# A change to a kernel

A Trainium2 kernel in raw Bass. Each change is traced through the code before it is run; then its result is given, and at the end why.

## The inputs

From the reference program:

~~~python
D_MODEL = 1024
BATCH = 1
SEQ = 256
DEPTH = 2
N_A_LAYERS = DEPTH // 2
N_B_LAYERS = DEPTH - N_A_LAYERS
QB = 128
DA_HEAD_DIM = 64
DA_HEADS = D_MODEL // (2 * DA_HEAD_DIM)
DA_QK = DA_HEADS * 2 * DA_HEAD_DIM
DA_V = DA_HEADS * 2 * DA_HEAD_DIM
DA_IN = 2 * DA_QK + DA_V + DA_V
LAMBDA_INIT = tuple(0.8 - 0.6 * math.exp(-0.3 * l) for l in range(N_A_LAYERS))
SB_HEAD_DIM = 64
SB_HEADS = D_MODEL // SB_HEAD_DIM
SB_W = SB_HEADS * SB_HEAD_DIM
SB_IN = SB_W + SB_W
ROPE_THETA = 500000.0
ROT_DIM = DA_HEAD_DIM // 4
RMS_EPS = 1e-6
N_AB_LAYERS = (DEPTH + 1) // 2
N_C_LAYERS = DEPTH // 2
M_HEADS = 4
M_QK_DIM = 64
M_V_DIM = 128
M_CHUNK = 64
GATE_SOFTCAP = 15.0
G_HEADS = 4
G_K_DIM = 128
G_V_DIM = 128
G_CHUNK = 64
SHORT_CONV = 4
C_HEADS = 8
C_K_DIM = D_MODEL // C_HEADS
C_V_DIM = D_MODEL // C_HEADS
C_CHUNK = 32
D_FF = 2816
FFN_CONV = 3
EPS = 1e-6
M_QK = M_HEADS * M_QK_DIM
M_V = M_HEADS * M_V_DIM
G_QK = G_HEADS * G_K_DIM
G_V = G_HEADS * G_V_DIM
def setup_inputs(seed=0):
    out = dict(first_inputs(seed))
    for name, value in second_inputs(seed + 1).items():
        if name != "x":
            out[name + "_2"] = value
    return out
def setup_inputs(seed=0):
    import zlib
    import numpy as np
    out = dict(_drawn_inputs(seed))
    spreads = {}
    factors = {'a_q_norm': 3.567,
     'a_k_norm': 3.083,
     'a_lk2': 8.0,
     'a_subln': 2.781,
     'kv_norm': 4.094,
     'b_norm': 3.904,
     'norm_gains_2': 3.275,
     'ab_m_norm_2': 8.0,
     'ab_g_a_log_2': 8.0,
     'ab_g_dt_bias_2': 3.098,
     'ab_g_norm_2': 8.0,
     'c_lb_logits_2': 8.0,
     'c_norm_2': 8.0,
     'ffn_conv_b_2': 8.0}
    for name, (base, spread) in spreads.items():
        noise = np.random.default_rng([zlib.crc32(name.encode()), seed]).standard_normal(out[name].shape)
        drawn = base * np.exp(spread * noise) if base else spread * noise
        out[name] = __import__('jax').numpy.asarray(drawn.astype(out[name].dtype))
    for name, factor in factors.items():
        out[name] = (out[name] * factor).astype(out[name].dtype)
    return out
~~~

## The kernel

This version passes the check below. Parts that the changes do not touch are left out, as marked.

~~~python
import itertools
import math
import numpy as np
import concourse.bass as bass
from concourse import mybir
F32 = mybir.dt.float32
F32R = mybir.dt.float32r
I32 = mybir.dt.int32
ALU = mybir.AluOpType
ACT = mybir.ActivationFunctionType
AX = mybir.AxisListType
P = 128
D = 1024
S = 256
ST = S // P
KT = D // P
NC = 512
EPS = 1e-6
# ... lines 19 to 22 left out
FT = D_FF // P
# ... lines 24 to 35 left out
def _rows():
# ... lines 37 to 44 left out
    for l in range(2):
        for i, name in enumerate(("tap0", "tap1", "tap2", "bias")):
# ... lines 47 to 49 left out
def _const():
    at = 0
    for name, n in [("causal_neg", P), ("cos", ST * ROT // 2), ("sin", ST * ROT // 2), ("upper", P),
                    ("after", P), ("sb_neg", P), ("neg_ones", P), ("ones", P), ("sb_bias", P), ("stack", 16),
# ... lines 54 to 60 left out
def constant_table():
# ... lines 62 to 70 left out
    put("ones", 1.0)
# ... lines 72 to 139 left out
def weight_pieces(a):
    pieces = []
    def quarter(w, col, i):
        pieces.append(w[i * PK * P:(i + 1) * PK * P, col:col + NC].reshape(PK, P, NC).transpose(1, 0, 2))
    def chunks(w, first, n):
        for c in range(n):
            for i in range(4):
                quarter(w, first + c * NC, i)
    def out(w, order=A_OUT):
        for c, i in order:
            quarter(w, c * NC, i)
# ... lines 151 to 188 left out
        self.queue, self.done, self.value = queue, nc.alloc_semaphore(f"{name}_done"), {}
# ... lines 190 to 192 left out
    def mark(self, *step):
        self.count += 1
        if step:
            self.value[step] = self.count
        return 1
    def also(self, *step):
        self.value[step] = self.count
    def wait_ge(self, other, *step):
        value = other.value.get(step, 1)
        if self.met.get(other.done.name, 0) < value:
            self.met[other.done.name] = value
            self.q.wait_ge(other.done, value)
def build(nc, a, out):
# ... lines 206 to 218 left out
    big = sb("big", 4 * ST * D)
# ... lines 220 to 238 left out
    psum = nc.alloc_psum_tensor("psum", [P, 8, NC], F32)
    def c_(name, lo=0, hi=None):
        at, n = CONST[name]
        return const[:, at + lo:at + (n if hi is None else hi)]
# ... lines 243 to 245 left out
    def view(buf, at, *dims):
        n = 1
        for d in dims:
            n *= d
        v = buf[:, at:at + n]
        if len(dims) == 1:
            return v
        names = "abcd"[:len(dims)]
        return v.rearrange(f"p ({' '.join(names)}) -> p {' '.join(names)}",
                           **{m: d for m, d in zip(names[1:], dims[1:])})
# ... lines 256 to 277 left out
    def act_hi():
# ... lines 279 to 285 left out
        act.q.activation(w_hi[i % SPLIT][:, :], raw[i % RAW][:, :], ACT.Copy).then_inc(act.done, act.mark("hi", i))
    def dve_lo():
        i = dve.turn
        dve.turn += 1
        if i >= n_pieces:
            return
        dve.wait_ge(act, "hi", i)
        dve.q.tensor_tensor(w_lo[i % SPLIT][:, :], raw[i % RAW][:, :], w_hi[i % SPLIT][:, :].bitcast(F32),
                            ALU.subtract).then_inc(dve.done, dve.mark("lo", i))
# ... lines 295 to 299 left out
    def mm(o, lhs, rhs, start=True, stop=True, loose=False):
        kw = {"skip_group_check": True} if loose else {}
        return pe.q.matmul(o, lhs, rhs, start=start, stop=stop, **kw)
# ... lines 303 to 307 left out
    def tr(o, src, n=P):
        return pe.q.transpose(o, src, ident[0:n, 0:n])
# ... lines 310 to 354 left out
    def token_products(n, i, t, src_t, bank):
        hi, lo = (view(w[n % SPLIT], 0, PK, NC) for w in (w_hi, w_lo))
        for kk in range(PK):
            k = i * PK + kk
            last = mm3(psum[:, bank, :], [v[:, k, t * P:(t + 1) * P] for v in src_t], (hi[:, kk, :], lo[:, kk, :]),
# ... lines 360 to 371 left out
    def act_token_half(name, c, dst, pair, norm=None):
        act.wait_ge(pe, "half0", name, c)
        scale = 1.0
        if norm:
            act.wait_ge(act, "rstd", norm, 0)
            scale = norm_rstd[norm][0]
        act.q.activation(dst[:, 0], psum[:, 2 * pair, :], ACT.Copy, scale=scale).then_inc(
# ... lines 379 to 387 left out
    def act_feature_half(name, c, dst, pair, scale=1.0):
        act.wait_ge(pe, "half0", name, c)
        act.q.activation(dst[:, 0:2, :], psum[:, 2 * pair, :].rearrange("p (f t) -> p f t", f=2), ACT.Copy,
                         scale=scale).then_inc(act.done, act.mark("ev", name, c))
    def dve_feature_half(name, c, dst, pair, scale=1.0):
        dve.wait_ge(pe, "half1", name, c)
        dve.q.tensor_scalar(dst[:, 2:4, :], psum[:, 2 * pair + 1, :].rearrange("p (f t) -> p f t", f=2), scale, None,
# ... lines 395 to 397 left out
    eps1, eps4, eps64 = tiny(1), tiny(1), tiny(1)
    def act_rstd(sums, n, dst, *step, eps=eps1):
        act.wait_ge(pool, "eps")
        act.q.activation(dst, sums, ACT.Ln, scale=1.0 / n, bias=eps).then_inc(act.done, act.mark("ln", *step))
        act.wait_ge(act, "ln", *step)
        act.q.activation(dst, dst, ACT.Exp, scale=-0.5).then_inc(act.done, act.mark("rstd", *step))
# ... lines 404 to 424 left out
    def pe_rms_row(name, bank, *free):
# ... lines 426 to 428 left out
        for t in range(ST):
            last = mm(psum[:, bank, t * P:(t + 1) * P], c_("ones"), rms_diag[:, t, :])
        last.then_inc(pe.done, pe.mark("rms_row", name))
    def dve_rms_row(name, bank):
        dve.wait_ge(pe, "rms_row", name)
        dve.q.tensor_copy(rms_row, psum[:, bank, 0:S]).then_inc(dve.done, dve.mark("rms_row", name))
    def dve_feature_rms(name, c, dst, pair, scale, norm):
        dve.wait_ge(dve, "rms_row", norm)
        for b in range(2):
            dve.wait_ge(pe, f"half{b}", name, c)
            dve.q.scalar_tensor_tensor(dst[:, 2 * b:2 * b + 2, :],
                                       psum[:, 2 * pair + b, :].rearrange("p (f t) -> p f t", f=2), scale,
                                       rms_row.unsqueeze(1).broadcast_to([P, 2, S]), ALU.mult, ALU.mult).then_inc(
                dve.done, dve.mark(EV[b], name, c))
    def pe_feature(name, src, kk, ready, bank=None):
        b = 4 + kk if bank is None else bank
        for step in ready:
            pe.wait_ge(*step)
        for j in range(2):
            for t in range(ST):
                last = tr(psum[:, b, (j * ST + t) * P:(j * ST + t + 1) * P],
# ... lines 450 to 453 left out
    def act_first_features(name, dst, gain):
        act.wait_ge(pe, "turned", name, 0)
        for k in range(2):
            act.q.activation(dst[0][:, k, :], x_turned(k), ACT.Copy, scale=gain(k)).then_inc(
# ... lines 458 to 464 left out
    def act_feature(name, kk, dsts, turned=None, bank=None):
        b = 4 + kk if bank is None else bank
        act.wait_ge(pe, "turned", turned or name, kk)
        for (hi, lo), gain in dsts:
            for j in range(2):
                last = act.q.activation(hi[:, 2 * kk + j, :], psum[:, b, j * S:(j + 1) * S], ACT.Copy,
                                        scale=gain(2 * kk + j) if gain else 1.0)
        last.then_inc(act.done, act.mark("hi", name, kk))
    def dve_feature(name, kk, dsts, bank=None):
        b = 4 + kk if bank is None else bank
# ... lines 475 to 566 left out
    def act_first_hi(half):
        act.q.wait_ge(arrived[0] if half else in_half, 16)
        cs = slice(half * NC, (half + 1) * NC)
        act.q.activation(w_hi[0][:, cs], raw[0][:, cs], ACT.Copy).then_inc(act.done, act.mark("first_hi", half))
# ... lines 571 to 612 left out
    def pool_start():
        pool.q.memset(warm, 1.0).then_inc(pool.done, pool.mark("warm"))
        pool.q.memset(eps1, EPS)
        pool.q.memset(eps4, 4 * EPS)
        pool.q.memset(eps64, DA_DIM * EPS).then_inc(pool.done, pool.mark("eps"))
# ... lines 618 to 652 left out
    proj = view(big, 0, ST, 4 * D)
# ... lines 654 to 689 left out
    def act_a_gates(c):
        for b in range(2):
            act.wait_ge(pe, f"half{b}", "A", c)
            act.q.activation(a_chunk(c)[:, b], psum[:, b, :], ACT.Silu, scale=norm_rstd["na"][b]).then_inc(
# ... lines 694 to 711 left out
    def pe_a_turn(c):
# ... lines 713 to 719 left out
        for t in range(ST):
            for j in range(4):
                last = tr(psum[:, b + t, j * P:(j + 1) * P], a_chunk(c)[:, t, j * P:(j + 1) * P])
# ... lines 723 to 735 left out
    def act_a_turned(c):
        act.wait_ge(pe, "A.turned", c)
        act.q.activation(a_feat(c)[:, :, 0:P], b4(A_TURN_BANK[c]), ACT.Copy, scale=qk_col[:, c % 2:c % 2 + 1]).then_inc(
# ... lines 739 to 782 left out
    def pe_a_mixed(h):
# ... lines 784 to 791 left out
        for j in range(3):
            last = tr(bt[:, j * P:(j + 1) * P], mixed[h % 2][:, j * P:(j + 1) * P])
# ... lines 794 to 807 left out
    def act_a_mixed(h):
# ... lines 809 to 811 left out
        act.q.activation(mixed_t[h % 2], bt[:, 0:3 * P], ACT.Copy).then_inc(act.done, act.mark("A.mixT", h))
    def act_a_probs(h):
# ... lines 814 to 817 left out
        for t in range(ST):
            for c in range(2):
                g = 2 * (h % 4) + c
                last = act.q.activation(probs[z][:, c, tile_cols[t]], sc[:, c, tile_cols[t]], ACT.Exp,
                                        bias=peak[z][:, t, c:c + 1], scale=qk_rstd[:, 2 * (h // 4), t, g:g + 1],
# ... lines 823 to 932 left out
    def act_a():
# ... lines 934 to 940 left out
        act.q.activation(ident_r[:, :], ident, ACT.Copy)
        act.q.activation(causal_r[:, :], c_("causal_neg"), ACT.Copy).then_inc(act.done, act.mark("A.causal"))
# ... lines 943 to 1016 left out
    def dve_a_parameters():
# ... lines 1018 to 1021 left out
        for i, (name, half) in enumerate((("cos", 0), ("sin", 1), ("sin", 0), ("cos", 1))):
            last = dve.q.tensor_tensor(
                turns[:, :, i], c_(name).rearrange("p (t d) -> p t d", t=ST).unsqueeze(1).broadcast_to([P, 2, ST, 8]),
# ... lines 1025 to 1117 left out
    bv_tok, b_gate = view(big, 0, ST, D), view(big, ST * D, KT, S)
    bo_t, by_t = view(big, 2 * ST * D, KT, S), normed[:, :, :].rearrange("p t (j s) -> p (t j) s", s=S)
# ... lines 1120 to 1137 left out
    def pe_b_quarter(n):
        if n < 16:
# ... lines 1140 to 1142 left out
            pe.also("B.quarter", n)
# ... lines 1144 to 1180 left out
    def pe_b_value(hp):
        i, bank = hp % 2, 2 + hp % 2
# ... lines 1183 to 1188 left out
        for c, r, vh in heads:
            mm(psum[r, bank, 0:S], bv_tok[:, 0, vh], stick[i][:, c, 0:S], True, False, True)
        for c, r, vh in heads:
            last = mm(psum[r, bank, P:S], bv_tok[:, 1, vh], stick[i][:, c, S:384], False, True, True)
# ... lines 1193 to 1196 left out
    def act_yb(kk):
        act.wait_ge(dve, "B.gated", YB_PART[kk])
        act.wait_ge(pe, "B.quarter", 12 + kk)
        act.q.activation(u2_t[0][:, yb_tiles(kk), :], by_t[:, yb_tiles(kk), :], ACT.Copy).then_inc(
# ... lines 1201 to 1206 left out
    def act_b_soft(hp):
# ... lines 1208 to 1213 left out
        act.q.activation(work[i], work[i], ACT.Exp, scale=-1.0).then_inc(act.done, act.mark("B.exp", hp))
        act.wait_ge(act, "B.exp", hp)
        act.q.activation(work[i], work[i], ACT.Ln, bias=1.0).then_inc(act.done, act.mark("B.ln", hp))
    def act_b_neg():
        act.q.wait_ge(in_const, 16)
        act.q.activation(sb_neg_r[:, :], c_("sb_neg"), ACT.Copy)
        act.q.activation(neg_ones_r[:, :], c_("neg_ones"), ACT.Copy)
        act.q.activation(sb_bias_r[:, :], c_("sb_bias"), ACT.Copy).then_inc(act.done, act.mark("B.neg"))
# ... lines 1222 to 1387 left out
                    dve_feature("nb2", 2, NB2)
                    dve_feature("nb2", 3, NB2)
                    dve_rms_row("nb", 2)
            dve_feature_rms("B", c, b_features(c), c % 2, b_scale(c), "nb")
            if c == 0:
                dve_lower_bounds()
        for n in b_quarters(0):
            dve_b_quarter(n)
        dve_b_plus(0)
        dve_b_soft(0)
        for n in b_quarters(1):
            dve_b_quarter(n)
        for step in range(2, HP + 1):
            if step >= 3:
                dve_b_out(step - 3)
            dve_b_plus(step - 1)
            dve_b_soft(step - 1)
            dve_b_quarter(6 + step)
            if step == 7:
                dve_b_gated(0)
        dve_b_out(6)
        dve_b_quarter(15)
        dve_yb(0)
        dve_yb(1)
        dve_feature_rms("B", 7, b_gates(7), 0, 1.0, "nb")
        dve_b_out(7)
        dve_b_gated(1)
        dve_b_gated(2)
        dve_lo()
        dve_lo()
        dve_yb(2)
        dve_yb(3)
        dve_lo()
        dve_gate_w()
        for _ in range(3):
            dve_lo()
        dve_add("Bo", 0)
        dve_lo()
        dve_feature("n00", 0, N00)
        dve_feature("n00", 1, N00)
        dve_lo()
        dve_add("Bo", 1)
    cv = feat
    v1 = view(big, 0, ST, M_HEADS, P + 1)
    o_gate = view(big, 1032, ST, NC)
    g_gate = view(big, 2056, ST, NC)
# ... lines 1434 to 1439 stand in the diff
    sq_qk = [normed[:, i, :].rearrange("p (f s) -> p f s", s=S) for i in range(2)]
    taps_out = sq_qk
    ym = normed
    gu, gu_f = view(scr, 0, 4, ST, P), view(scr, 0, 2, NC)
    kd, state = view(scr, 0, 4, P), view(scr, 512, 4, P)
    dg = view(scr, 1024, 8, P)
    attn = view(scr, 2048, 8, P)
    at_ = view(scr, 3072, 8, P)
    at_near, at_far = view(scr, 4096, 8, HB), view(scr, 4608, 8, HB)
    cm = [view(scr, 5120 + i * 512, 8, HB) for i in range(2)]
    v_new, rhs = view(scr, 4096, ST, 4, P), view(scr, 5120, ST, 4, P)
    xb = view(scr, 6144, 2, 2, 4, HB)
    o_raw = view(scr, 6144, ST, 4, P)
    xt = view(scr, 7168, 8, P)
    yy = view(scr, 8192, 8, HB)
    g_sq = view(scr, 8192, ST, 4, P)
    gq, gk, gv = cv[:, 4:8, :], cv[:, 8:12, :], cv[:, 12:16, :]
    g_tok, th = tiny(ST, 16), tiny(ST, 8)
    f_soft, a_pos, a_s, a_s2, a_log1, beta, gate, u_tok, a_tok, enm = [tiny(ST, 4) for _ in range(10)]
    ln_rk, rk, b_rk, eps_q = [tiny(ST, 4) for _ in range(4)]
    ea, eg, b_eg = tiny(4), tiny(4), tiny(4)
    den, nd = tiny(ST, 4), tiny(ST, 4)
    half_rstd = tiny(ST)
    id4 = ident.unsqueeze(1).broadcast_to([P, 4, P])
    LAST = len(LEVELS) - 1
    K_, Q_, V_, M_ = range(4)
    AB_PAIR = (0, 1, 0, 1, 0, 1, 1)
    def quad(buf, q):
        return buf[:, 4 * q:4 * q + 4, :]
    def b4(b):
        return psum[:, b, :].rearrange("p (j n) -> p j n", n=P)
    def level_mask(i):
        return c_("levels", i * HB, (i + 1) * HB)
    def row_bcast(rows_of, h, dst):
        rows = slice(64 * (h // 2), 64 * (h // 2) + 2)
        return mm(dst, c_("select", h * P, (h + 1) * P)[rows, :], rows_of[rows, :])
    HEAD_ROWS = 66
    def head_rows_out(bank, t, tokens):
        for at in (0, 64):
            last = mm(psum[at:at + 2, bank, t * P:(t + 1) * P], tokens[:, t, at // 32:at // 32 + 2], ident)
        return last
    def tok_heads(v):
        return v.rearrange("p (t h) -> p t h", t=ST)
    def over_heads(v):
        return v.unsqueeze(2).broadcast_to([P, 4, P])
    def ab_evicted(c):
# ... lines 1486 to 1491 left out
    def act_gate_w():
        act.q.wait_ge(in_gate_w, 16)
        act.wait_ge(dve, "B.gated", 2)
        act.q.activation(gate_both[:, :, 0, :], gate_w[:, :, :], ACT.Copy).then_inc(act.done, act.mark("AB.gate_w"))
# ... lines 1496 to 1511 left out
    def pe_gate_tokens():
        pe.wait_ge(dve, "AB.g_row")
        for t in range(ST):
            last = mm(psum[:, 5, t * 16:(t + 1) * 16], g_row[0:32, t * P:(t + 1) * P], c_("stack")[0:32, :])
# ... lines 1516 to 1524 left out
    def act_gates():
        act.wait_ge(dve, "AB.g_tok")
        act.q.preload_act_table_set("silu_and_others")
        act.q.activation(th, g_tok[:, :, 0:8], ACT.Tanh, scale=1.0 / 15.0).then_inc(act.done, act.mark("AB.tanh"))
        act.q.preload_act_table_set("natural_log_exp_and_others")
        act.wait_ge(act, "AB.tanh")
        act.q.activation(f_soft, th[:, :, 4:8], ACT.Exp, scale=-15.0).then_inc(act.done, act.mark("AB.f_exp"))
        act.q.activation(a_pos, g_tok[:, :, 8:12], ACT.Abs).then_inc(act.done, act.mark("AB.a_abs"))
        act.q.activation(beta, g_tok[:, :, 12:16], ACT.Exp, scale=-1.0).then_inc(act.done, act.mark("AB.b_exp"))
        act.wait_ge(act, "AB.a_abs")
        act.q.activation(a_pos, a_pos, ACT.Exp, scale=-1.0).then_inc(act.done, act.mark("AB.a_exp"))
# ... lines 1536 to 1538 left out
        act.q.activation(f_soft, f_soft, ACT.Ln, bias=1.0).then_inc(act.done, act.mark("AB.f_ln"))
# ... lines 1540 to 1570 left out
    def pe_u():
        pe.wait_ge(act, "AB.f_ln")
        pe.wait_ge(dve, "AB.g_row")
        mm(psum[:, 4, 0:4], c_("upper"), f_soft[:, 0, :])
        mm(psum[:, 4, 4:8], c_("ones"), f_soft[:, 0, :], True, False)
        mm(psum[:, 4, 4:8], c_("upper"), f_soft[:, 1, :], False, True).then_inc(pe.done, pe.mark("AB.u"))
    def dve_u():
        dve.wait_ge(pe, "AB.u")
        dve.q.tensor_copy(u_tok, tok_heads(psum[:, 4, 0:8])).then_inc(dve.done, dve.mark("AB.u"))
# ... lines 1580 to 1588 left out
    def dve_c_row():
        dve.wait_ge(pe, "AB.a_rows")
        dve.q.tensor_tensor_scan(c_row[0:HEAD_ROWS, :], c_("ones")[0:HEAD_ROWS, 0:1].broadcast_to([HEAD_ROWS, S]),
                                 psum[0:HEAD_ROWS, 5, 0:S], 0.0,
                                 ALU.mult, ALU.max).then_inc(dve.done, dve.mark("AB.c_row"))
    def pe_c_tokens():
        pe.wait_ge(dve, "AB.c_row")
        for t in range(ST):
            last = tr(psum[:, 4, t * P:t * P + HEAD_ROWS], c_row[0:HEAD_ROWS, t * P:(t + 1) * P], HEAD_ROWS)
# ... lines 1598 to 1606 left out
    CONV = {K_: (8, "conv_g", 12, 4), Q_: (4, "conv_g", 12, 0), V_: (12, "conv_g", 12, 8), M_: (0, "conv_m", 4, 0)}
# ... lines 1608 to 1612 left out
    def act_tap3(c):
        tiles, taps, stride, base = CONV[c]
        act.wait_ge(dve, "ev", "AB", c)
        for f in range(4):
            act.q.activation(cv[:, tiles + f, :], raw_cv[c % 2][:, f, :], ACT.Copy,
                             scale=col(taps, 3 * stride + base + f)).then_inc(act.done, act.mark("tap3", c, f))
    def dve_taps_of(c, fs):
        tiles, taps, stride, base = CONV[c]
        for tap in (2, 1, 0):
            back = 3 - tap
            for f in fs:
                if tap == 2:
                    dve.wait_ge(act, "tap3", c, f)
                else:
                    dve.wait_ge(dve, "tap", c, tap + 1, f)
                dst = cv[:, tiles + f, :]
                dve.q.scalar_tensor_tensor(dst[:, back:], raw_cv[c % 2][:, f, 0:S - back],
                                           col(taps, tap * stride + base + f), dst[:, back:], ALU.mult,
                                           ALU.add).then_inc(dve.done, dve.mark("tap", c, tap, f))
        dve.also("conv", c)
    def act_v_product(n):
        tiles, taps, stride, base = CONV[V_]
        if n < 2:
            act.wait_ge(pe, "AB.ss", n)
            act.wait_ge(act, "AB.sq", n)
        else:
            act.wait_ge(pool, "AB.add", 0)
        for f in range(4):
            last = act.q.activation(taps_out[n % 2][:, f, :], raw_cv[0][:, f, :], ACT.Copy,
                                    scale=col(taps, (2 - n) * stride + base + f))
        last.then_inc(act.done, act.mark("AB.product", n))
    def pool_v_add(n):
        pool.wait_ge(act, "AB.product", n)
        pool.wait_ge(act, "tap3", V_, 3)
        if n:
            pool.wait_ge(pool, "AB.add", n - 1)
        dst = gv[:, :, n + 1:]
        pool.q.tensor_tensor(dst, dst, taps_out[n % 2][:, :, 0:S - n - 1], ALU.add).then_inc(
            pool.done, pool.mark("AB.add", n))
        if n == 2:
            pool.also("conv", V_)
    def act_conv_silu(c):
        tiles = CONV[c][0]
        act.wait_ge(pool if c == V_ else dve, "conv", c)
        act.q.activation(cv[:, tiles:tiles + 4, :], cv[:, tiles:tiles + 4, :], ACT.Silu).then_inc(
            act.done, act.mark("cv", c))
    def act_sq(c):
        act.wait_ge(act, "cv", c)
        act.wait_ge(act, "square", "n00", c)
        act.q.activation(sq_qk[c], cv[:, CONV[c][0]:CONV[c][0] + 4, :], ACT.Square).then_inc(
            act.done, act.mark("AB.sq", c))
# ... lines 1664 to 1673 stand in the diff
        for i in range(2):
            last = mm(psum[:, 6 + i, :], c_("after"), gu_f[:, i, :])
        last.then_inc(pe.done, pe.mark("AB.gsum"))
    def pe_eg():
        pe.wait_ge(dve, "AB.gate")
        mm(psum[:, 5, 0:4], c_("upper"), gate[:, 1, :]).then_inc(pe.done, pe.mark("AB.eg"))
# ... lines 1680 to 1691 stand in the diff
        act.wait_ge(pe, "AB.gsum")
        act.wait_ge(act, "AB.ln_rk")
        for h in range(4):
            for t in range(ST):
                last = act.q.activation(dg[:, 2 * h + t, :], psum[:, 6 + h // 2, (h % 2) * S + t * P:][:, 0:P], ACT.Exp,
                                        bias=ln_rk[:, t, h:h + 1])
            if h % 2:
                last.then_inc(act.done, act.mark("AB.dg", h // 2))
    def dve_b_rk():
        dve.wait_ge(act, "AB.rk")
        dve.wait_ge(dve, "AB.beta")
        dve.q.tensor_tensor(b_rk, beta, rk, ALU.mult).then_inc(dve.done, dve.mark("AB.b_rk"))
        dve.wait_ge(act, "AB.eg")
        dve.wait_ge(dve, "AB.b_rk")
        dve.q.tensor_tensor(b_eg, b_rk[:, 1, :], eg, ALU.mult).then_inc(dve.done, dve.mark("AB.b_eg"))
    def pe_b_rows():
        pe.wait_ge(dve, "AB.b_rk")
        pe.wait_ge(dve, "AB.enm")
        for t in range(ST):
            last = head_rows_out(4, t, b_rk)
        last.then_inc(pe.done, pe.mark("AB.b_rows"))
    def dve_b_rows():
        dve.wait_ge(pe, "AB.b_rows")
        dve.q.tensor_copy(b_row[0:HEAD_ROWS, :], psum[0:HEAD_ROWS, 4, 0:S]).then_inc(dve.done, dve.mark("AB.b_row"))
    def pe_b_bcast():
        pe.wait_ge(dve, "AB.b_row")
        pe.wait_ge(act, "AB.dg", 0)
        pe.wait_ge(act, "AB.dg", 1)
        for h in (0, 2, 1, 3):
            last = row_bcast(b_row, h, psum[:, 6 + h // 2, (h % 2) * S:(h % 2 + 1) * S])
        last.then_inc(pe.done, pe.mark("AB.b_bcast"))
    def pe_kk():
        pe.wait_ge(act, "cv", K_)
        pe.wait_ge(act, "AB.rk")
        pe.wait_ge(act, "AB.eg")
        pe.wait_ge(dve, "AB.b_row")
        for j in range(8):
            last = mm(psum[:, 4 + j // 4, (j % 4) * P:(j % 4 + 1) * P], gk[:, j // 2, blk(j)], gk[:, j // 2, blk(j)])
            if j % 4 == 3:
                last.then_inc(pe.done, pe.mark("AB.kk", j // 4))
    def dve_at():
        for q in range(2):
            dve.wait_ge(act, "AB.dg", q)
            dve.wait_ge(pe, "AB.b_bcast")
            dve.q.tensor_tensor(quad(at_, q), quad(dg, q), b4(6 + q), ALU.mult).then_inc(
                dve.done, dve.mark("AB.at0", q))
            dve.wait_ge(pe, "AB.kk", q)
            dve.wait_ge(dve, "AB.at0", q)
            for dst, g, cols in ((at_near, 0, 0), (at_near, 1, 1), (at_far, 0, 1)):
                r, cols = halves[g], halves[cols]
                last = dve.q.tensor_tensor(quad(dst, q)[halves[side(q, g)]], quad(at_, q)[r, :, cols],
                                           b4(4 + q)[r, :, cols], ALU.mult)
            last.then_inc(dve.done, dve.mark("AB.at", q))
    def pe_kq():
        pe.wait_ge(act, "cv", Q_)
        for q in range(2):
            pe.wait_ge(dve, "AB.at0", q)
            for j in range(4 * q, 4 * q + 4):
                last = mm(psum[:, 6 + q, (j % 4) * P:(j % 4 + 1) * P], gk[:, j // 2, blk(j)], gq[:, j // 2, blk(j)])
            last.then_inc(pe.done, pe.mark("AB.kq", q))
    def pe_k_t():
        pe.wait_ge(dve, "AB.at", 1)
        for h in range(4):
            last = tr(psum[:, 5, h * P:(h + 1) * P], gk[:, h, 0:P])
        last.then_inc(pe.done, pe.mark("AB.k_t"))
    def dve_attn():
        for q in range(2):
            dve.wait_ge(pe, "AB.kq", q)
            dve.q.tensor_tensor(quad(attn, q), quad(dg, q), b4(6 + q), ALU.mult).then_inc(
                dve.done, dve.mark("AB.attn", q))
    def dve_kd():
        dve.wait_ge(pe, "AB.k_t")
        for h in range(4):
            last = dve.q.tensor_scalar(kd[:, h, :], psum[:, 5, h * P:(h + 1) * P], dg[:, 2 * h, P - 1:P], None, ALU.mult)
# ... lines 1766 to 1773 stand in the diff
    def x_(q, j):
        return xb[:, q, 0, j, :]
    def xt_(q, j):
        return xb[:, q, 1, j, :]
    def h4(b, half=0):
        return psum[:, b, 4 * HB * half:4 * HB * (half + 1)].rearrange("p (j n) -> p j n", n=HB)
    def pe_cm_t():
        pe.wait_ge(pool, "AB.cm", 0)
        for q in range(2):
            pe.wait_ge(dve, *(("AB.kd",) if q else ("AB.eps_q",)))
            for j in range(4):
                for g in halves:
                    last = mm(h4(4 + q)[g, j, :], cm[0][g, 4 * q + j, :], ident[g, g])
            last.then_inc(pe.done, pe.mark("AB.cm_t", q))
    def dve_level0():
        id64 = c_("ident64").unsqueeze(1).broadcast_to([P, 4, HB])
        for q in range(2):
            dve.wait_ge(pe, "AB.cm_t", q)
            dve.q.scalar_tensor_tensor(xb[:, q, 0], h4(4 + q), -1.0, id64, ALU.mult, ALU.add)
            dve.wait_ge(pool, "AB.cm", 0)
            if q == 0:
                last = dve.q.scalar_tensor_tensor(xb[:, q, 1], quad(cm[0], q), -1.0, id64, ALU.mult, ALU.add)
            else:
                for g in range(2):
                    r = halves[side(q, g)]
                    last = dve.q.scalar_tensor_tensor(xb[halves[g], q, 1], quad(cm[0], q)[r], -1.0, id64[r], ALU.mult,
                                                      ALU.add)
            last.then_inc(dve.done, dve.mark("AB.xx", 0, q))
    def pe_cx(i):
        if i < LAST:
            pe.wait_ge(pool, "AB.cm", i)
        for q in range(2):
            pe.wait_ge(dve, "AB.xx", i - 1, q)
        for j in range(4):
            for g in range(2) if i < LAST else (1,):
                for q in range(2):
                    if i < LAST:
                        r = halves[side(q, g)]
                        last = mm(h4(4 + q)[halves[g], j, :], cm[i % 2][r, 4 * q + j, :], x_(q, j)[r])
                    else:
                        r = halves[side(q, 0)]
                        last = mm(h4(4 + q)[HB:P, j, :], at_far[r, 4 * q + j, :], x_(q, j)[r])
        last.then_inc(pe.done, pe.mark("AB.cx", i, 1))
        pe.also("AB.cx", i, 0)
    def act_yy(i):
        g = slice(0, P) if i < LAST else halves[1]
        for q in range(2):
            act.wait_ge(pe, "AB.cx", i, q)
            act.q.activation(quad(yy, q)[g], h4(4 + q)[g], ACT.Copy).then_inc(act.done, act.mark("AB.yy", i, q))
    def pe_xy(i):
        for q in range(2):
            pe.wait_ge(act, "AB.yy", i, q)
            if i < LAST:
                pe.wait_ge(dve, "AB.attn", q)
        if i < LAST:
            for j in range(4):
                for g in range(2):
                    r = halves[g]
# ... lines 1832 to 1852 left out
    def act_xt():
        for q in range(2):
            act.wait_ge(dve, "AB.xx", LAST - 1, q)
        for g in halves:
            last = act.q.activation(xt.rearrange("p (q j) n -> p q j n", q=2)[g, :, :, g], xb[g, :, 1], ACT.Copy)
# ... lines 1858 to 1895 left out
    def act_dm():
        act.wait_ge(dve, "AB.dm")
        act.q.activation(dm, dm, ACT.Exp, scale=-1.0).then_inc(act.done, act.mark("AB.dm"))
    def dve_dm_causal():
        diag = dm.rearrange("p h (j n) -> p h j n", n=P)[:, :, 0:3:2, :]
        dve.wait_ge(act, "AB.dm")
        dve.q.tensor_tensor(diag, diag, c_("upper").unsqueeze(1).unsqueeze(1).broadcast_to([P, 4, 2, P]),
# ... lines 1903 to 1973 left out
    def dve_g_sums(t):
# ... lines 1975 to 1978 left out
        dve.wait_ge(dve, "AB.eps_q")
        dve.q.scalar_tensor_tensor(sums, sums, 1.0 / P, eps_q[:, t, :], ALU.mult, ALU.add).then_inc(
            dve.done, dve.mark("sums", "G", t))
    def act_g_rstd(t):
        rstd = head_rstd["G"][:, t, :]
        act.wait_ge(dve, "sums", "G", t)
        act.q.activation(rstd, head_sums["G"][:, t, :], ACT.Ln).then_inc(act.done, act.mark("ln", "G", t))
        act.wait_ge(act, "ln", "G", t)
        act.q.activation(rstd, rstd, ACT.Exp, scale=-0.5).then_inc(act.done, act.mark("rstd", "G", t))
# ... lines 1988 to 2000 left out
    def act_yab(kk):
        act_feature("yab", kk, [(u2_t, gain_of("m_norm"))], bank=YAB_BANK[kk])
    def dve_yab(kk):
        dve_feature("yab", kk, [(u2_t, gain_of("m_norm"))], YAB_BANK[kk])
    def pe_v_t():
        pe.wait_ge(act, "cv", V_)
        for t in range(ST):
            pe.wait_ge(dve, "AB.xx", LAST - 1, 1 - t)
            for h in range(4):
                last = tr(psum[:, 6 + t, h * P:(h + 1) * P], gv[:, h, t * P:(t + 1) * P])
# ... lines 2011 to 2027 left out
    def act_n(t):
        act.wait_ge(pe, "AB.n", t)
        act.wait_ge(pe, "AB.cx", LAST, 1)
        act.q.activation(v_new[:, t], b4(6), ACT.Copy).then_inc(act.done, act.mark("AB.n", t))
    def pe_state():
        pe.wait_ge(act, "AB.n", 0)
        pe.wait_ge(dve, "AB.v_beta", 1)
        for h in range(4):
            last = mm(psum[:, 7, h * P:(h + 1) * P], kd[:, h, :], v_new[:, 0, h, :])
# ... lines 2037 to 2041 left out
    def act_state():
        act.wait_ge(pe, "AB.state")
        act.q.activation(state, b4(7), ACT.Copy).then_inc(act.done, act.mark("AB.state"))
    def act_o0():
        act.wait_ge(pe, "AB.o", 0)
        act.q.activation(o_raw[:, 0], b4(4), ACT.Copy).then_inc(act.done, act.mark("AB.o", 0))
# ... lines 2048 to 2060 left out
    def pe_n1():
        pe.wait_ge(dve, "AB.rhs1")
        for h in range(4):
            last = mm(psum[:, 6, h * P:(h + 1) * P], xt[:, 2 * h + 1, :], rhs[:, 1, h, :])
        last.then_inc(pe.done, pe.mark("AB.n", 1))
    def pe_qs():
        for h in range(4):
            last = mm(psum[:, 7, h * P:(h + 1) * P], gq[:, h, P:S], state[:, h, :])
        last.then_inc(pe.done, pe.mark("AB.qs"))
    def dve_qs():
        dve.wait_ge(pe, "AB.qs")
        dve.q.tensor_tensor(o_raw[:, 1], b4(7), over_heads(eg), ALU.mult).then_inc(dve.done, dve.mark("AB.qs"))
    def pe_o1():
        pe.wait_ge(act, "AB.n", 1)
        pe.wait_ge(act, "AB.o", 0)
        for h in range(4):
            last = mm(psum[:, 4, h * P:(h + 1) * P], attn[:, 2 * h + 1, :], v_new[:, 1, h, :])
        last.then_inc(pe.done, pe.mark("AB.o", 1))
    def dve_o1():
        dve.wait_ge(pe, "AB.o", 1)
        dve.wait_ge(dve, "AB.qs")
        dve.q.tensor_tensor(o_raw[:, 1], o_raw[:, 1], b4(4), ALU.add).then_inc(dve.done, dve.mark("AB.o", 1))
    def pe_mix0(n):
        c, i = A_OUT[n]
        free = by_bank(ab_evicted(6)) if c else [[(dve, "yab", "lo", 0)], [(dve, "yab", "lo", 1)]]
        pe_quarter("mix0", c, i, "tokens", u2_t, "yab", c, *free)
    def pe_ab():
        def quarter(n, between=None):
            pe_ab_quarter(n // 4, n % 4, between)
        def pe_xy_and_rows():
            pe_xy(4)
            pe_cb()
        quarter(0)
        for kk in range(2, 4):
            pe_n00_feature(kk)
        quarter(1)
        pe_gate_rows()
        pe_rms_row("n00", 7, (dve, "n00", "lo", 3))
        quarter(2, pe_gate_tokens)
        quarter(3)
        pe_u()
        quarter(4)
        pe_a_rows()
        quarter(5)
        quarter(6)
        pe_gsum()
# ... lines 2107 to 2116 stand in the diff
        pe_b_bcast()
        pe_kk()
        quarter(12)
# ... lines 2120 to 2126 stand in the diff
        quarter(15)
        pe_xy(1)
        quarter(16, lambda: pe_cx(2))
        pe_xy(2)
        quarter(17)
        pe_cx(3)
        quarter(18)
        pe_xy(3)
        quarter(19)
        pe_cx(4)
        quarter(20, pe_xy_and_rows)
        pe_cx(5)
        quarter(21)
        pe_xy(5)
        pe_m_scores(0)
        quarter(22)
        pe_v_t()
        pe_m_values(0)
        pe_cx(6)
        quarter(23)
        pe_xy(6)
        pe_m_scores(1)
        quarter(24)
        pe_n0()
        pe_m_values(1)
        pe_state()
        quarter(25)
        pe_ks()
        pe_qs()
        quarter(26)
        pe_yab(0)
        pe_yab(1)
        pe_n1()
        quarter(27)
        pe_o1()
        for n in range(3):
            pe_mix0(n)
        pe_yab(2)
        pe_yab(3)
        for n in range(3, 6):
            pe_mix0(n)
        pe_last_quarters("mix0", 1, u2_t, "yab", 1)
    def act_ab():
        def table(name):
            act.q.preload_act_table_set({"ln": "natural_log_exp_and_others", "silu": "silu_and_others"}[name])
        act_hi()
        act_rms_tile("n00", "Bo", 0)
        act_feature("n00", 2, N00)
        act_feature("n00", 3, N00)
        act_hi()
        act_rms_tile("n00", "Bo", 1)
        act.wait_ge(act, "rstd", "n00", 1)
        for t in range(ST):
            last = act.q.activation(half_rstd[:, t:t + 1], norm_rstd["n00"][t], ACT.Copy, scale=0.5)
        last.then_inc(act.done, act.mark("AB.half_rstd"))
        act_hi()
        act_gates()
        act_hi()
        act_hi()
        act_hi()
        act_tap3(K_)
        act_hi()
        table("silu")
        act_hi()
        act_conv_silu(K_)
        act_sq(K_)
# ... lines 2193 to 2198 stand in the diff
        act_dg()
        act_enm()
        act_hi()
        table("silu")
        act_hi()
        act_conv_silu(Q_)
        act_sq(Q_)
        act_hi()
        act_tap3(V_)
        act_hi()
        act_v_product(0)
        act_hi()
        act_v_product(1)
        act_hi()
        act_yy(1)
        act_hi()
        act_tap3(M_)
        act_yy(2)
        act_hi()
        act_v_product(2)
        act_hi()
        act_yy(3)
        act_conv_silu(M_)
        act_hi()
        act.wait_ge(pe, "half0", "AB", 4)
        act.wait_ge(pool, "AB.v1")
        act.q.activation(v1[:, 0, :, 0:P], b4(0), ACT.Copy, scale=norm_rstd["n00"][0]).then_inc(
            act.done, act.mark("ev", "AB", 4))
        act_yy(4)
        act_hi()
        act_conv_silu(V_)
        table("ln")
        act_hi()
        act_yy(5)
        act_dm()
        table("silu")
        act_hi()
        act_xt()
        act_hi()
        act_yy(6)
        act_hi()
        act.wait_ge(act, "AB.half_rstd")
        for b in range(2):
            act.wait_ge(pe, f"half{b}", "AB", 5)
            act.q.activation(o_gate[:, b], psum[:, 2 + b, :], ACT.Tanh, scale=half_rstd[:, b:b + 1]).then_inc(
                act.done, act.mark(EV[b], "AB", 5))
# ... lines 2245 to 2258 left out
        for b in range(2):
            act.wait_ge(pe, f"half{b}", "AB", 6)
            act.q.activation(g_gate[:, b], psum[:, 2 + b, :], ACT.Silu, scale=norm_rstd["n00"][b]).then_inc(
                act.done, act.mark(EV[b], "AB", 6))
        table("ln")
        act_hi()
        act_g_rstd(0)
        act_g_square(1)
        act_hi()
        act_g_rstd(1)
        act_hi()
        act_hi()
        act_yab(2)
        act_yab(3)
        act_hi()
        act_hi()
        act_mix_first(0, "yab")
        act_hi()
        act_mix_end(0, "ab")
    def dve_ab():
        dve_lo()
        dve_feature("n00", 2, N00)
        dve_feature("n00", 3, N00)
        dve_lo()
        dve_rms_diag("n00")
        dve_lo()
        dve_gate_rows()
        dve_rms_row("n00", 7)
        dve_gate_tokens()
        dve_gates()
        dve_lo()
        dve_u()
        dve_ab_evict(K_)
        dve_lo()
        dve_taps_of(K_, range(2))
        dve_lo()
        dve_lo()
        dve_taps_of(K_, range(2, 4))
        dve_lo()
        dve_c_row()
        dve_lo()
        dve_ab_evict(Q_)
        dve_enm()
        dve_lo()
        dve_b_rk()
        dve_taps_of(Q_, range(2))
        dve_lo()
        dve_b_rows()
        dve_taps_of(Q_, range(2, 4))
        dve_lo()
        dve_at()
# ... lines 2310 to 2317 stand in the diff
        dve_lo()
        dve_ab_evict(M_)
        dve_xx(1)
        dve_lo()
        dve_taps_of(M_, range(2))
        dve_xx(2)
        dve_lo()
        dve_taps_of(M_, range(2, 4))
        dve_xx(3)
        dve.wait_ge(pe, "half1", "AB", 4)
        dve.wait_ge(pool, "AB.v1")
        dve.q.tensor_scalar(v1[:, 1, :, 0:P], b4(1), norm_rstd["n00"][1], None, ALU.mult).then_inc(
            dve.done, dve.mark("ev", "AB", 4))
        dve_lo()
        dve_lo()
        dve_xx(4)
        dve_lo()
        dve_dm()
        dve_lo()
        dve_dm_causal()
        dve_xx(5)
        dve_lo()
        dve_m_scores(0)
        dve_v_t()
        dve_lo()
        dve_m_out(0)
        dve_xt()
        dve_lo()
        dve_m_scores(1)
        dve_lo()
        dve_m_out(1)
        dve_m_gated()
        dve_m_sums()
        dve_ks()
        dve_m_heads()
        dve_lo()
        dve_qs()
        dve_lo()
        dve_yab(0)
        dve_yab(1)
        dve_g_sums(0)
        dve_o1()
        dve_g_gated(0)
        dve_g_gated(1)
        dve_g_heads(0)
        dve_g_sums(1)
        dve_lo()
        dve_g_heads(1)
# ... lines 2366 to 2375 left out
    def pool_ab():
# ... lines 2377 to 2381 left out
        pool.q.tensor_tensor(gu, c_("upper").unsqueeze(1).unsqueeze(1).broadcast_to([P, 4, ST, P]),
# ... lines 2383 to 2397 left out
        pool.q.tensor_tensor(attn, attn, c_("upper").unsqueeze(1).broadcast_to([P, 8, P]), ALU.mult).then_inc(
# ... lines 2399 to 2410 left out
    def act_mix_first(l, y):
# ... lines 2412 to 2416 left out
        act.q.activation(mix_part, mix_sums[:, 0, :], ACT.Identity, scale=1.0 / D, bias=eps1).then_inc(
# ... lines 2418 to 2423 left out
    def act_mix_end(l, name):
        rstd = post_rstd[name]
        act.wait_ge(act, "mix_part", l)
        for t in range(ST):
            act_mix_square(l, 1, t)
            act.wait_ge(act, "mix_sq", l, 1, t)
            act.q.activation(rstd[:, t:t + 1], mix_sums[:, 1, t:t + 1], ACT.Ln, scale=1.0 / D,
                             bias=mix_part[:, t:t + 1]).then_inc(act.done, act.mark("ln", name, t))
            act.wait_ge(act, "ln", name, t)
            act.q.activation(rstd[:, t:t + 1], rstd[:, t:t + 1], ACT.Exp, scale=-0.5).then_inc(
# ... lines 2434 to 2466 left out
    def pe_x_turn(norm, t, kk):
        for j in range(2):
            k = 2 * kk + j
            last = tr(x_turned(k)[:, t * P:(t + 1) * P], x_res[:, t, k * P:(k + 1) * P])
# ... lines 2471 to 2494 left out
    def pe_up(l, j, name):
        for part in range(2):
# ... lines 2497 to 2500 left out
            for group in ((0, 1, 2, 3),) if j else ((0, 1), (2, 3)):
# ... lines 2502 to 2506 left out
                for i in range(2):
                    for kk in group:
                        if part + kk // 2 == 0:
                            pe.wait_ge(dve, f"n{l}2", "lo", 0, kk)
                        k, bank = part * KT // 2 + kk, 2 * (j % 2) + i
                        mm(psum[:, bank, :], hi[:, i, kk, :], u_both[:, k, :, :].rearrange("p a s -> p (a s)"), k == 0,
                           False, True)
                for i in range(2):
                    for kk in group:
                        k, bank = part * KT // 2 + kk, 2 * (j % 2) + i
                        last = mm(psum[:, bank, 0:S], lo[:, i, kk, :], u_f[0][:, k, :], False, k == KT - 1, True)
            last.then_inc(pe.done, pe.mark("used", n))
        pe.also("up", l, j)
    def act_up(l, j):
        bank = 2 * (j % 2)
# ... lines 2522 to 2524 left out
        act.q.activation(up_sum[j % 2], psum[:, bank:bank + 2, 0:S], ACT.Copy).then_inc(act.done, act.mark("up", l, j))
    def dve_up_sum(l, j):
        bank = 2 * (j % 2)
        dve.wait_ge(act, "up", l, j)
        dve.q.tensor_tensor(up_sum[j % 2], psum[:, bank:bank + 2, S:2 * S], up_sum[j % 2], ALU.add).then_inc(
# ... lines 2530 to 2534 left out
    def act_taps(l, j):
# ... lines 2536 to 2538 left out
        for i in range(2):
            last = act.q.activation(conv[j % 2][:, i, :], up_sum[j % 2][:, i, :], ACT.Identity,
                                    scale=col(f"tap2_{l}", j + i * FT), bias=col(f"bias_{l}", j + i * FT))
# ... lines 2542 to 2564 left out
    def act_hid(l, j):
# ... lines 2566 to 2568 left out
        act.q.activation(hid[j % HIDDEN][0][:, :], prod[j % 2], ACT.Copy).then_inc(act.done, act.mark("hid", l, j))
# ... lines 2570 to 2735 left out
    whole = {1: scr[:, 0:2048], 2: big[:, 7168:8192]}
# ... lines 2737 to 2739 left out
    ci, cg = view(big, 0, ST, D), view(big, 2048, ST, D)
    att, att1 = view(big, 4096, 16, P), view(big, 6144, 8, P)
# ... lines 2742 to 2771 left out
    def act_c_ex(g):
        hs = heads_of(g)
        act.wait_ge(dve, "C.f", g)
        act.q.activation(ex[:, hs, :], fe[:, hs, :], ACT.Exp, scale=-1.0).then_inc(act.done, act.mark("C.ex", g))
    def act_c_ln(g):
        hs = heads_of(g)
        act.wait_ge(act, "C.ex", g)
        act.q.activation(rc[:, hs, :], ex[:, hs, :], ACT.Ln, bias=1.0).then_inc(act.done, act.mark("C.ln", g))
    def act_c_gates_end(g):
        hs = heads_of(g)
        act.wait_ge(act, "C.ln", g)
        act.q.activation(rc[:, hs, :], rc[:, hs, :], ACT.Exp, scale=-1.0).then_inc(act.done, act.mark("C.rc", g))
# ... lines 2784 to 2837 left out
    def dve_c_diag(g):
        dve.wait_ge(pe, "C.diag", g)
        dve.q.tensor_tensor(group_near(g), psum[:, c_bank(1, g), 0:8 * NEAR].rearrange("p (j n) -> p j n", n=NEAR),
                            c_("near_ident").unsqueeze(1).broadcast_to([P, 8, NEAR]), ALU.mult).then_inc(
# ... lines 2842 to 2895 left out
    def dve_c_kept(i, g):
# ... lines 2897 to 2903 left out
        mask = c_("near", 16 * i, 16 * (i + 1)).rearrange("p (b n) -> p b n", n=n)
# ... lines 2905 to 2907 left out
    def act_c_near(g):
        act.wait_ge(dve, "C.kept", FAR - 1, g)
        act.wait_ge(pool, "C.att0")
        for lo in range(0, P, NEAR):
            block = slice(lo, lo + NEAR)
            last = act.q.activation(group_att(g)[block, :, block], group_near(g)[block], ACT.Copy)
        last.then_inc(act.done, act.mark("C.near", g))
    def act_c_kept(i, g):
# ... lines 2916 to 2919 left out
        for b in range(P // (2 * n)):
            rows_in_block = slice(2 * n * b, 2 * n * b + n)
            last = act.q.activation(group_att(g)[rows_in_block, :, 2 * n * b + n:2 * n * (b + 1)],
                                    src[rows_in_block, :, b, :], ACT.Copy)
        last.then_inc(act.done, act.mark("C.kept", i, g))
    def act_c_att1(g):
        act.wait_ge(pe, "C.level", len(LEVELS), g)
        act.q.activation(att1[:, heads_of(g), :], b4(c_bank(len(LEVELS), g)), ACT.Copy).then_inc(
# ... lines 2928 to 2961 left out
    def act_c_gate(g):
        c = 6 + g
        for b in range(2):
            act.wait_ge(pe, f"half{b}", "C", c)
            act.q.activation(c_dst(c)[:, b], psum[:, 2 * (c % 2) + b, :], ACT.Silu, scale=norm_rstd["n10"][b]).then_inc(
# ... lines 2967 to 3174 left out
    for engine in (pe, act, dve, pool, sp):
# ... lines 3176 to 3192 left out
~~~

## The check

Each version is built for the chip and then run in the instruction-level simulator with its race detector on. The run must end, and the outputs must be finite and agree with the reference within bounds. A version can fail by a data race, a semaphore race, a deadlock, NaN or inf, wrong values, a read of memory that it has not written, or a refusal by the build. The simulator fills memory that was never written with NaN and refuses most reads of bytes that still belong to an earlier tile. The race detector takes semaphore waits and drains, with what follows from them, as order. Queue order serves between TensorE's matmuls and transposes, except in the row-tile case below; on another engine it does not order a compute instruction's write after an earlier compute instruction's read, whatever the distance. It also counts as data races, when nothing orders them, two engines on one PSUM bank and 32-partition quadrant, reads included; two matmuls from different row tiles of one tiling mode into one bank and quadrant; and two Pool instructions in which different Q7 cores both read or both write the same 16 partitions, the cores being counted from each operand's start partition. A wait on an engine's compute instruction covers its earlier compute instructions. Most reads of SBUF or PSUM bytes last written under another tensor's name are refused, padding included.

## Change 1, to the kernel above

~~~diff
--- before.py
+++ after.py
@@ -1434,6 +1434,7 @@
     gate_both = over_big("gate_both", 3080, KT, 2, 16)
     g_row = view(big, 3336, S)
     hm, m_sq = view(big, 3080, ST, 4, P), view(big, 4104, ST, 4, P)
+    ss_row = view(big, 3336, S)
     c_row, b_row = view(big, 5128, S), view(big, 5384, S)
     raw_cv = [view(big, 5896 + i * 1024, 4, S) for i in range(2)]
     dm = view(big, 5896, M_HEADS, 384)
@@ -1664,10 +1665,16 @@
     def pe_ss(c, bank, free):
         pe.wait_ge(act, "AB.sq", c)
         pe.wait_ge(*free)
+        for h in range(4):
+            last = mm(psum[32 * h:32 * h + 32, bank, S:2 * S], c_("ones", 0, 32), sq_qk[c][:, h, :])
+        last.then_inc(pe.done, pe.mark("AB.ss", c))
+    def pe_ss_tokens(c, bank):
+        pe.wait_ge(*((dve, "AB.eps_row") if c else (act, "AB.ln_ss")))
         for t in range(ST):
-            for h in range(4):
-                last = mm(psum[:, bank, 8 + t * 4 + h:9 + t * 4 + h], sq_qk[c][:, h, t * P:(t + 1) * P], c_("ones", 0, 1))
-        last.then_inc(pe.done, pe.mark("AB.ss", c))
+            last = tr(psum[:, bank, S + t * P:S + (t + 1) * P], ss_row[:, t * P:(t + 1) * P])
+        last.then_inc(pe.done, pe.mark("AB.ss_tok", c))
+    def ss_tokens(bank):
+        return psum[:, bank, S:2 * S].rearrange("p (t h i) -> p t h i", t=ST, h=4)[:, :, :, 0]
     def pe_gsum():
         pe.wait_ge(pool, "AB.gu")
         pe.wait_ge(dve, "rms_row", "n00")
@@ -1680,12 +1687,13 @@
     def act_eg():
         act.wait_ge(pe, "AB.eg")
         act.q.activation(eg, psum[:, 5, 0:4], ACT.Exp).then_inc(act.done, act.mark("AB.eg"))
-    def act_rk():
+    def act_ln_ss():
         act.wait_ge(pe, "AB.ss", K_)
         act.wait_ge(pool, "eps")
-        act.q.activation(ln_rk, tok_heads(psum[:, 5, 8:16]), ACT.Ln, bias=eps1).then_inc(act.done, act.mark("AB.ln_ss"))
-        act.wait_ge(act, "AB.ln_ss")
-        act.q.activation(ln_rk, ln_rk, ACT.Copy, scale=-0.5).then_inc(act.done, act.mark("AB.ln_rk"))
+        act.q.activation(ss_row, psum[:, 5, S:2 * S], ACT.Ln, bias=eps1).then_inc(act.done, act.mark("AB.ln_ss"))
+    def act_rk():
+        act.wait_ge(pe, "AB.ss_tok", K_)
+        act.q.activation(ln_rk, ss_tokens(5), ACT.Copy, scale=-0.5).then_inc(act.done, act.mark("AB.ln_rk"))
         act.wait_ge(act, "AB.ln_rk")
         act.q.activation(rk, ln_rk, ACT.Exp).then_inc(act.done, act.mark("AB.rk"))
     def act_dg():
@@ -1766,8 +1774,11 @@
         last.then_inc(dve.done, dve.mark("AB.kd"))
     def dve_eps_q():
         dve.wait_ge(pe, "AB.ss", Q_)
-        dve.q.tensor_scalar(eps_q, tok_heads(psum[:, 4, 8:16]), EPS, P * EPS, ALU.add, ALU.mult).then_inc(
-            dve.done, dve.mark("AB.eps_q"))
+        dve.q.tensor_scalar(ss_row, psum[:, 4, S:2 * S], EPS, P * EPS, ALU.add, ALU.mult).then_inc(
+            dve.done, dve.mark("AB.eps_row"))
+    def dve_eps_q_tokens():
+        dve.wait_ge(pe, "AB.ss_tok", Q_)
+        dve.q.tensor_copy(eps_q, ss_tokens(4)).then_inc(dve.done, dve.mark("AB.eps_q"))
     halves = (slice(0, HB), slice(HB, P))
     def side(q, g):
         return 1 - g if q else g
@@ -2107,10 +2118,11 @@
         quarter(7)
         quarter(8)
         pe_c_tokens()
-        quarter(9)
         pe.wait_ge(dve, "AB.c_row")
         pe_eg()
         pe_ss(K_, 5, (dve, "AB.c_row"))
+        quarter(9)
+        pe_ss_tokens(K_, 5)
         quarter(10)
         pe_b_rows()
         quarter(11)
@@ -2120,7 +2132,7 @@
         pe_kq()
         pe_ss(Q_, 4, (dve, "AB.at", 0))
         pe_k_t()
-        quarter(13)
+        quarter(13, lambda: pe_ss_tokens(Q_, 4))
         pe_cm_t()
         quarter(14)
         pe_cx(1)
@@ -2193,6 +2205,7 @@
         act_hi()
         table("ln")
         act_hi()
+        act_ln_ss()
         act_tap3(Q_)
         act_rk()
         act_eg()
@@ -2310,8 +2323,9 @@
         dve_lo()
         dve_ab_evict(V_)
         dve_attn()
-        dve_lo()
         dve_eps_q()
+        dve_lo()
+        dve_eps_q_tokens()
         dve_kd()
         dve_level0()
         dve_lo()
~~~

### Trace

1. The hunks in order.
 - H1: new name `ss_row = view(big, 3336, S)`, the same words of `big` as `g_row`.
 - H2: `pe_ss` becomes four matmuls into partitions 32h..32h+31, columns 256:512. New are `pe_ss_tokens` (two transposes into those columns) and `ss_tokens` (a strided PSUM view).
 - H3: `act_ln_ss` is split from `act_rk`; the step `AB.ss_tok` is new.
 - H4: `dve_eps_q` writes `ss_row` (`AB.eps_row`); `dve_eps_q_tokens` writes `eps_q` (`AB.eps_q`).
 - H5, H6: PE order. `pe_eg` and `pe_ss(K_)` go before `quarter(9)`, the tokens after it; the Q tokens go inside `quarter(13)`.
 - H7: ACT order, `act_ln_ss()` before `act_tap3(Q_)`.
 - H8: DVE order, `dve_eps_q` before `dve_lo`, tokens after it.

2. H1, extents in words: `g_row` and `ss_row` are 3336..3592, `gate_both` is 3080..3336 (8·2·16 = 256), `g_gate` ends at 2056 + 1024 = 3080. Only `g_row` and `hm` (3080..4104) overlap `ss_row`. Could `g_row` still be needed? Its printed reader is `pe_gate_tokens`, inside `quarter(2)`. The first `ss_row` write waits on `AB.ss` K, a later PE instruction, and a wait covers that engine's earlier ones. The write also covers partitions 32 to 127, where layer B's `b_gate` lay. `act_gate_w` waits on `B.gated` 2, and the chain through DVE's `AB.c_row`, PE and ACT comes after that too. `hm`'s writers are left out, but `dve_m_out` comes far later in DVE's list, after the wait on `AB.ss_tok` Q. The reuse is ordered.

3. H2 shapes. For h = 0, 1, 3: lhsT `ones[:, 0:32]` is 128 by 32, rhs `sq_qk[c][:, h, :]` is 128 by 256, output is partitions 0..31, 32..63, 96..127, columns 256..511. That is 1 KiB of one 2 KiB bank. Is an output start of 96 legal? The Trainium skill's tensor-engine page gives 0/32/64/96 as the column tile starts, and measures a 16-tile arrangement that needs the last one. All four have K = 128, so there is one row tile, and the PSUM page lets column tiles share a bank in disjoint partitions. Each `start` clears written-bits only in its own bank and quadrant, so no matmul disturbs another. A builder check at 96 is not printed.

4. Values. Row 32h+i holds head h's sum for every i in 0..31, so all 128 rows of `ss_row` are filled. Transposing tile t puts token p, row 32h+i at column 256 + 128t + 32h + i. `ss_tokens` splits 256 columns as t=2, h=4, i=32 and takes i=0: for t=1, h=3 that is column 256+128+96 = 480. The result is `[P, 2, 4]`, the shape of `ln_rk` and `eps_q`. The formulas are kept: Ln(sum+EPS)·(−0.5) and (sum+EPS)·P·EPS. `bias=eps1` keeps its `pool` wait, and `table("ln")` precedes `act_ln_ss`.

5. Bank 5, K side. `pe_eg` and `pe_ss` wait on `AB.c_row`, so DVE's read of bank 5 is over. `act_ln_ss` waits on `AB.ss`, so it reads after the writes, `pe_eg`'s included. Can PE write bank 5 while ACT reads it? The next PE write there is `pe_ss_tokens(K_, 5)`, which waits on `(act, "AB.ln_ss")`. ACT's next reads, `act_rk` and `act_eg`, follow the wait on `AB.ss_tok`. Then `pe_kk` waits on `AB.rk` and `AB.eg` before writing banks 4 and 5. The quarters use `2 * pair` and the next bank, 0 to 3. Closed on each side.

6. Bank 4, Q side. `pe_kk` filled all 512 columns; DVE reads them in `dve_at` q=0, and `pe_ss(Q_, 4, (dve, "AB.at", 0))` waits for that. `dve_eps_q` waits on `AB.ss` Q. The transposes wait on `AB.eps_row`; `dve_eps_q_tokens` waits on `AB.ss_tok` Q; `pe_cm_t` q=0 waits on `AB.eps_q`, now marked by the token copy. `pe_k_t` writes bank 5 meanwhile, after `AB.at` 1. No two engines meet in bank 4.

7. `ss_row` between its two lives. ACT writes, PE reads in `pe_ss_tokens(K_)`, and DVE writes again after `AB.ss` Q, later on PE than those transposes. This orders both the overwrite after the read and, through `AB.ln_ss`, the second write after the first.

8. Deadlock on K. PE before `quarter(9)` now needs `AB.sq` K and `AB.c_row`. Does either engine need quarter 9 first? ACT runs 8 `act_hi` before `act_sq(K_)`, and DVE 8 `dve_lo` before `dve_c_row`. With a lead of L pieces, the eighth is piece 7+L and reuses the slot of piece 7+L−SPLIT; L cannot exceed SPLIT, so quarter 7 at most. Then `act_ln_ss` follows ten `act_hi`, needing at most quarter 9 used, which PE completes before waiting on `AB.ln_ss`. `act_rk` already depended on quarter 9, since the old `pe_ss` stood after it. DVE's `dve_lo` before `dve_b_rk` numbers ten, enough for quarter 9. No cycle.

9. Deadlock on Q. `dve_eps_q` now precedes the fourteenth `dve_lo`. Its wait needs `pe_ss(Q_)`, directly behind `pe_kq`, on which `dve_attn` has already waited. The extra condition is `AB.sq` Q, issued by ACT right after `cv` Q, which `pe_kq` needs too. `AB.eps_row` is therefore marked before quarter 13 asks for its low piece, and that `dve_lo` precedes the token wait. Where `quarter` calls `between` is left out, but beginning, middle or end meets the same order.

10. Moved waits and names. `act_v_product(n)` waits on `AB.ss` n before overwriting `sq_qk[n]`; the mark still stands on the last matmul reading it. `act_dg` waits on `AB.ln_rk`, and `dve_g_sums` on `AB.eps_q`; both remain. In `pe_ss_tokens`, c = K_ = 0 picks `(act, "AB.ln_ss")`, c = 1 picks `(dve, "AB.eps_row")`, and both unpack correctly.

11. Operands. Transposes read SBUF fp32 and write fp32 PSUM; `act_rk` and `dve_eps_q_tokens` have one PSUM input each with a free step of 32 elements; no Pool or DMA touches PSUM. These are legal.

12. Forecast. No fault was found. The riskiest access is the transpose back over the columns just read, in banks 5 and 4, closed by `pe.wait_ge(*((dve, "AB.eps_row") if c else (act, "AB.ln_ss")))`. What remains is an unseen builder rule on the start at partition 96. The version is expected to pass.

Verdict before the run: it passes the check (chance of passing: 85 in 100).

### Result

The version passed the check.

## Why change 1 passed

A near version failed with a data race:

~~~text
PsumBankConflict: PSUM bank conflict (core 0): PE WRITE(psum) and the earlier DVE READ(psum) both use PSUM bank 4, partitions 0-31, and nothing orders them: the earlier instruction is DVE instruction #422 and engine PE is only synchronized with DVE instructions through #421.
Prior Instruction I-9030 : DVE TensorCopy out=[dt.float32@small_set+785:[[1024, 128], [1, 8]]] in=[dt.float32@psum_set+2304:[[4096, 128], [32, 8]]]  update:S[dve_done]++1
[cut]
~~~

From that version to this one:

~~~diff
--- before.py
+++ after.py
@@ -1792,6 +1792,5 @@
         pe.wait_ge(pool, "AB.cm", 0)
         for q in range(2):
-            if q:
-                pe.wait_ge(dve, "AB.kd")
+            pe.wait_ge(dve, *(("AB.kd",) if q else ("AB.eps_q",)))
             for j in range(4):
                 for g in halves:
@@ -2327,7 +2326,7 @@
         dve_eps_q()
         dve_lo()
+        dve_eps_q_tokens()
         dve_kd()
         dve_level0()
-        dve_eps_q_tokens()
         dve_lo()
         dve_lo()
~~~

The easiest place to break is bank 4 after the Q-side transposes. `dve_eps_q_tokens` reads `ss_tokens(4)` there, and PE soon writes the same bank in `pe_cm_t` (q=0) and `pe_cx(1)`. Here `pe_cm_t` waits on `AB.eps_q`, marked by the token copy. That wait also covers PE's later writes, `pe_cx(1)` among them. The copy stands before `dve_kd()` and `dve_level0()`, so the wait can be met.

In the near version the copy came after `dve_level0()` and `pe_cm_t` waited on nothing from DVE for q=0. The message's read, `psum_set+2304` with `[32, 8]`, is that copy: 2304 = 4·512 + 256. It is DVE #422, and PE is synchronized only through #421. That fits `pe_cx(1)`, whose waits on `AB.xx` 0 end at `dve_level0`, the call just before the copy. PE's instruction is not printed, so `pe_cx(1)` is likely rather than shown.

Moving the copy alone would leave `pe_cm_t` q=0 without an order against it; adding the wait alone would make PE wait for a copy that follows `dve_level0`, which itself waits for `pe_cm_t` (both not run). The rule, that two engines on one PSUM bank and quadrant need an order, comes from the message and from the Trainium skill's PSUM page, for reads and writes alike.

On a chip. No chip run of this version is shown, and a pass in the simulator leaves that open.

The trace in hindsight. The forecast was right. Step 6 decided it: "`pe_cm_t` q=0 waits on `AB.eps_q`, now marked by the token copy". It did not go on to `pe_cx(1)`, the likely writer in the near run; the same wait covers that write.

Step 2 is false in "only `g_row` and `hm`": among printed views of `big`, `b_gate` (2048..4096), `cg` (2048..4096) and `proj` (0..8192) also cover 3336..3592. The step itself treats `b_gate` later, and the verdict does not change.

Step 2 on `hm`'s writers, step 8 on SPLIT and the lead, and step 9 on where `between` runs rest on left-out lines. So does step 9's "before quarter 13 asks for its low piece": which `dve_lo` makes that piece depends on the same lead, and with a lead PE may ask before `AB.eps_row` is marked, which makes no cycle. The result settles the doubts of steps 3 and 12 about a start at partition 96: the build accepts it.

To carry over. When a reduction is put back through a PSUM bank and copied out by another engine, check that the next matmuls into that bank wait for the copy, and that the copy is issued before anything that itself waits on those matmuls.
